# Prompt attention inner loop reordered: diagonal score blocks first, causal mask moved after the exponential, value products batched per unit, row-maximum pass done in tile pairs, with bank, ring and filler budgets re-split

A Trainium2 kernel in Tile, reviewed for correctness before it was run.

## The reference

~~~python
import jax, jax.numpy as jnp
from jax import lax
import numpy as np
D_MODEL = 1024
BATCH = 1
SEQ = 2048
DEPTH = 1
DEC_BATCH = 8
DEC_SEQ = 1
PAST_LEN = 512
PAGE_SIZE = 128
D_MIX = D_MODEL
D_ATT = D_MIX // 2
D_CHK = D_MIX - D_ATT
HEAD_DIM = 64
N_HEADS = D_ATT // HEAD_DIM
CHUNK = 128
CH_GROUP = 128
N_GROUPS = D_CHK // CH_GROUP
Q_BLOCK = 128
EPS = 1e-6
SCALE = HEAD_DIM ** -0.5
SPLIT_IDX = (D_ATT, 2 * D_ATT, 3 * D_ATT, 3 * D_ATT + N_HEADS, 4 * D_ATT + N_HEADS,
             4 * D_ATT + N_HEADS + D_CHK, 4 * D_ATT + N_HEADS + 2 * D_CHK)
D_IN = 4 * D_ATT + N_HEADS + 3 * D_CHK
kernel_name = 'hymba_fox_chunk_gmlp_decode_step'
def rms_norm(x, g):
    xf = x.astype(jnp.float32)
    y = xf * lax.rsqrt(jnp.mean(xf * xf, axis=-1, keepdims=True) + EPS)
    return (y * g.astype(jnp.float32)).astype(x.dtype)
def branch_inputs(x, g_norm, w_in, b_f, g_q, g_k, g_v):
    B, S, _ = x.shape
    h = rms_norm(x, g_norm)
    p = h @ w_in
    q, k, v, fz, za, u, gv, zc = jnp.split(p, SPLIT_IDX, axis=-1)
    q = rms_norm(q.reshape(B, S, N_HEADS, HEAD_DIM), g_q)
    k = rms_norm(k.reshape(B, S, N_HEADS, HEAD_DIM), g_k)
    v = v.reshape(B, S, N_HEADS, HEAD_DIM)
    logf = jax.nn.log_sigmoid((fz + b_f).astype(jnp.float32))
    u = u.reshape(B, S, N_GROUPS, CH_GROUP)
    gv = rms_norm(gv.reshape(B, S, N_GROUPS, CH_GROUP), g_v.reshape(N_GROUPS, CH_GROUP))
    return q, k, v, logf, za, u, gv, zc
def fox_prompt(q, k, v, logf):
    f32 = jnp.float32
    B, S, H, Dh = q.shape
    c = jnp.cumsum(logf, axis=1).transpose(0, 2, 1)
    kf = k.astype(f32)
    vf = v.astype(f32)
    qf = q.astype(f32)
    pos_k = jnp.arange(S)
    def block(i):
        start = i * Q_BLOCK
        qb = lax.dynamic_slice_in_dim(qf, start, Q_BLOCK, axis=1)
        cb = lax.dynamic_slice_in_dim(c, start, Q_BLOCK, axis=2)
        s = jnp.einsum('bqhd,bkhd->bhqk', qb, kf) * SCALE
        s = s + cb[:, :, :, None] - c[:, :, None, :]
        pos_q = start + jnp.arange(Q_BLOCK)
        s = jnp.where(pos_k[None, :] <= pos_q[:, None], s, -jnp.inf)
        pr = jax.nn.softmax(s, axis=-1)
        return jnp.einsum('bhqk,bkhd->bqhd', pr, vf)
    o = lax.map(block, jnp.arange(S // Q_BLOCK))
    return o.transpose(1, 0, 2, 3, 4).reshape(B, S, H, Dh)
def fox_sample(q, k, v, logf, k_past, v_past, logf_past):
    f32 = jnp.float32
    P = k_past.shape[1]
    T = q.shape[1]
    kk = jnp.concatenate([k_past.astype(f32), k.astype(f32)], axis=1)
    vv = jnp.concatenate([v_past.astype(f32), v.astype(f32)], axis=1)
    c = jnp.cumsum(jnp.concatenate([logf_past.astype(f32), logf], axis=1), axis=1).transpose(0, 2, 1)
    s = jnp.einsum('bqhd,bkhd->bhqk', q.astype(f32), kk) * SCALE
    s = s + c[:, :, P:, None] - c[:, :, None, :]
    mask = jnp.arange(P + T)[None, :] <= (P + jnp.arange(T))[:, None]
    s = jnp.where(mask, s, -jnp.inf)
    pr = jax.nn.softmax(s, axis=-1)
    return jnp.einsum('bhqk,bkhd->bqhd', pr, vv)
def chunk_mix(gv, w_s, b_s):
    B, S, G, C = gv.shape
    n = -(-S // CHUNK)
    vp = jnp.pad(gv, ((0, 0), (0, n * CHUNK - S), (0, 0), (0, 0))).reshape(B, n, CHUNK, G, C)
    w = w_s * jnp.tril(jnp.ones((CHUNK, CHUNK), w_s.dtype))
    s = jnp.einsum('gts,bnsgc->bntgc', w, vp) + b_s.T[None, None, :, :, None]
    return s.reshape(B, n * CHUNK, G, C)[:, :S]
def merge(x, attn, za, mix, u, zc, w_out):
    B, S, _ = x.shape
    a = attn.astype(x.dtype).reshape(B, S, D_ATT) * jax.nn.silu(za)
    m = (u * mix.astype(x.dtype)).reshape(B, S, D_CHK) * jax.nn.silu(zc)
    return x + jnp.concatenate([a, m], axis=-1) @ w_out
def setup_inputs(seed: int = 0) -> dict:
    key = jax.random.key(seed)
    ks = jax.random.split(key, 16)
    f32 = jnp.float32
    n_pages = PAST_LEN // PAGE_SIZE
    n_used = DEC_BATCH * n_pages
    n_phys = n_used + (n_used + 3) // 4
    nrm = jax.random.normal
    x_prompt = nrm(ks[0], (BATCH, SEQ, D_MODEL), f32)
    x_sample = nrm(ks[1], (DEC_BATCH, DEC_SEQ, D_MODEL), f32)
    cache_k = nrm(ks[2], (DEPTH, n_phys, PAGE_SIZE, N_HEADS, HEAD_DIM), f32)
    cache_v = nrm(ks[3], (DEPTH, n_phys, PAGE_SIZE, N_HEADS, HEAD_DIM), f32)
    cache_logf = jax.nn.log_sigmoid(3.0 + nrm(ks[4], (DEPTH, n_phys, PAGE_SIZE, N_HEADS), f32))
    page_table = jax.random.permutation(ks[5], n_phys)[:n_used].reshape(DEC_BATCH, n_pages).astype(jnp.int32)
    g_norm = 1.0 + 0.02 * nrm(ks[6], (DEPTH, D_MODEL), f32)
    w_in = nrm(ks[7], (DEPTH, D_MODEL, D_IN), f32) * D_MODEL ** -0.5
    b_f = 3.0 + 0.5 * nrm(ks[8], (DEPTH, N_HEADS), f32)
    g_q = 1.0 + 0.02 * nrm(ks[9], (DEPTH, HEAD_DIM), f32)
    g_k = 1.0 + 0.02 * nrm(ks[10], (DEPTH, HEAD_DIM), f32)
    g_v = 1.0 + 0.02 * nrm(ks[11], (DEPTH, D_CHK), f32)
    w_s = nrm(ks[12], (DEPTH, N_GROUPS, CHUNK, CHUNK), f32) * CHUNK ** -0.5
    b_s = 1.0 + 0.1 * nrm(ks[13], (DEPTH, N_GROUPS, CHUNK), f32)
    w_out = nrm(ks[14], (DEPTH, D_MIX, D_MODEL), f32) * D_MIX ** -0.5
    return {'x_prompt': x_prompt, 'x_sample': x_sample, 'cache_k': cache_k, 'cache_v': cache_v,
            'cache_logf': cache_logf, 'page_table': page_table, 'g_norm': g_norm, 'w_in': w_in,
            'b_f': b_f, 'g_q': g_q, 'g_k': g_k, 'g_v': g_v, 'w_s': w_s, 'b_s': b_s, 'w_out': w_out}
def reference(x_prompt, x_sample, cache_k, cache_v, cache_logf, page_table, g_norm, w_in,
              b_f, g_q, g_k, g_v, w_s, b_s, w_out):
    DB = x_sample.shape[0]
    P = page_table.shape[1] * PAGE_SIZE
    xp, xs = x_prompt, x_sample
    kp_l, vp_l, lp_l, ks_l, vs_l, ls_l, gs_l = [], [], [], [], [], [], []
    for l in range(DEPTH):
        q, k, v, logf, za, u, gv, zc = branch_inputs(xp, g_norm[l], w_in[l], b_f[l], g_q[l], g_k[l], g_v[l])
        attn = fox_prompt(q, k, v, logf)
        mix = chunk_mix(gv, w_s[l], b_s[l])
        xp = merge(xp, attn, za, mix, u, zc, w_out[l])
        kp_l.append(k); vp_l.append(v); lp_l.append(logf)
        q2, k2, v2, logf2, za2, u2, gv2, zc2 = branch_inputs(xs, g_norm[l], w_in[l], b_f[l], g_q[l], g_k[l], g_v[l])
        k_past = cache_k[l][page_table].reshape(DB, P, N_HEADS, HEAD_DIM)
        v_past = cache_v[l][page_table].reshape(DB, P, N_HEADS, HEAD_DIM)
        logf_past = cache_logf[l][page_table].reshape(DB, P, N_HEADS)
        attn2 = fox_sample(q2, k2, v2, logf2, k_past, v_past, logf_past)
        mix2 = chunk_mix(gv2, w_s[l], b_s[l])
        xs = merge(xs, attn2, za2, mix2, u2, zc2, w_out[l])
        ks_l.append(k2); vs_l.append(v2); ls_l.append(logf2); gs_l.append(gv2)
    k_prompt = jnp.stack(kp_l); v_prompt = jnp.stack(vp_l); logf_prompt = jnp.stack(lp_l)
    k_sample = jnp.stack(ks_l); v_sample = jnp.stack(vs_l); logf_sample = jnp.stack(ls_l)
    gv_sample = jnp.stack(gs_l)
    return (xp, xs, k_prompt, v_prompt, logf_prompt, k_sample, v_sample, logf_sample, gv_sample)
_drawn_inputs = setup_inputs
def setup_inputs(seed=0):
    import zlib
    import numpy as np
    out = dict(_drawn_inputs(seed))
    spreads = {}
    factors = {'cache_logf': 3.08, 'g_norm': 2.721, 'g_q': 25.047, 'g_v': 7.463}
    for name, (base, spread) in spreads.items():
        noise = np.random.default_rng([zlib.crc32(name.encode()), seed]).standard_normal(out[name].shape)
        drawn = base * np.exp(spread * noise) if base else spread * noise
        out[name] = __import__('jax').numpy.asarray(drawn.astype(out[name].dtype))
    for name, factor in factors.items():
        out[name] = (out[name] * factor).astype(out[name].dtype)
    return out
~~~

## The kernel before

This version passed the check below.

Parts that the change does not touch are left out, as marked.

~~~python
from contextlib import ExitStack
from itertools import chain
import concourse.bass as bass
import concourse.tile as tile
from concourse import bass_utils, mybir
from concourse.masks import make_identity
from concourse._compat import with_exitstack
F32 = mybir.dt.float32
F32R = mybir.dt.float32r
BF16 = mybir.dt.bfloat16
I32 = mybir.dt.int32
AF = mybir.ActivationFunctionType
ALU = mybir.AluOpType
AX = mybir.AxisListType
PSUM = bass.MemoryType.PSUM
DRAM = bass.MemoryType.DRAM
P = 128
SEQ = 2048
D = 1024
KT = D // P
NT = SEQ // P
NH = 8
HD = 64
NG = 4
EPS = 1e-6
SCALE = HD ** -0.5
BIG = 1e30
DB = 8
NPG = 4
D_IN = 3592
OQ, OK, OV, OF = 0, 512, 1024, 1536
OZA, OU, OGV, OZC = 1544, 2056, 2568, 3080
NCP = 2
FILL = 0.50
FILL7 = 0.95
FLAG = 7000.0
WOLAG = 9000.0
WOSTEP = 1500.0
OLAG = 9000.0
GTLAG = 8000.0
STLAG = 5000.0
STLAST = 2500.0
SLAG = 3000.0
LAG = 6400.0
AVB = 8
WK = 11
FGAP = 1500.0
NSC = 2
NTP = 3
NAV = 2
UNITS = [(h, c) for h in range(6) for c in range(4)] + [(6, 0), (6, 1), (6, 2), (7, 0), (6, 3), (7, 1), (7, 2), (7, 3)]
AHEAD = 0.8
QLEAD = 6
PRE = 1.2
DEC = (3300, 15000, 26000, 14000)
DSTART = 1
DGATE = 6000.0
OAHEAD = 3
KORDER = (4, 5, 6, 7, 0, 1, 2, 3)
WOENG = ('act',)
OFIRST = 2
PAIRS = (14,)
KSTART = 8
PACE = 800.0
SSTART = 10000.0
NBET = 2
GLAG = 2500.0
RLAG = 2800.0
LAG2 = [0.0] * 14 + [1500.0, 6000.0]
TLAG = 1300.0
TLAG0 = 1300.0
ACLAG = 5000.0
@with_exitstack
def hymba_step(ctx, tc, x_prompt, x_sample, cache_k, cache_v, cache_logf, page_table, g_norm, w_in,
# ... lines 75 to 95 left out
    const = ctx.enter_context(tc.tile_pool(name="const", bufs=1))
    big = ctx.enter_context(tc.tile_pool(name="big", bufs=16))
    med = ctx.enter_context(tc.tile_pool(name="med", bufs=11))
    wk = ctx.enter_context(tc.tile_pool(name="wk", bufs=WK))
    sm = ctx.enter_context(tc.tile_pool(name="sm", bufs=12))
    dr = ctx.enter_context(tc.tile_pool(name="dr", bufs=1, space=DRAM))
    cnt = [0]
    def tname(t):
        cnt[0] += 1
        return f"{t}_{cnt[0]}"
    def s8(dt=F32, t="s8"):
        return big.tile([P, 2048], dt, tag="s8", name=tname(t))
    def s4(dt=F32, t="s4"):
        return med.tile([P, D], dt, tag="s4", name=tname(t))
    def raw2():
        return med.tile([P, 512], F32, tag="raw", bufs=3, name=tname("raw"))
    def s2(dt=F32, t="s2"):
        return wk.tile([P, 512], dt, tag="t2", name=tname(t))
    def small(n):
        return sm.tile([P, 8], F32, tag="sm", name=tname("sm"))[:, :n]
    pool_of = {}
    def bank(tag, n=512):
        pool, bufs = pool_of[tag]
        return pool.tile([P, n], F32, tag=tag, bufs=bufs, name=tname(tag))
    class Pe:
# ... lines 121 to 125 left out
    def pe(ns):
        Pe.clock += ns
    def later(ns, fn):
        Pe.given += 1
        Pe.waiting.append((Pe.clock + ns, Pe.given, fn))
        Pe.waiting.sort(key=lambda w_: w_[:2])
    def give():
        seen, last = len(nc.cur_bb.bb.instructions), Pe.last
        Pe.waiting.pop(0)[2]()
        for i in nc.cur_bb.bb.instructions[seen:] if last is not None else ():
            if i.engine != mybir.EngineType.PE:
                tc.add_manual_dep(i, last.name, mybir.DependencyInfo(mybir.DependencyClass.NoSync,
                                                                     mybir.DependencyReason.DATA), reason="given late")
    def pump(all_=False):
        while Pe.waiting and (all_ or Pe.waiting[0][0] <= Pe.clock):
            give()
        if not all_ and Pe.clock >= Pe.side:
# ... lines 143 to 145 left out
        if not all_ and Pe.clock >= Pe.decode:
            Pe.decode = Pe.clock + (next(Pe.steps, None) or 1e12)
    def mm(out, lhsT, rhs, start, stop, ns):
        Pe.last = nc.tensor.matmul(out, lhsT, rhs, start=start, stop=stop).ins
        pe(ns)
# ... lines 151 to 154 left out
    zero1 = const.tile([P, 1], F32, name="zero1")
    nc.vector.memset(zero1, 0.0)
    nc.scalar.activation(sm.tile([P, 8], F32, tag="sm", name="junk0")[:, :1], zero1, AF.Square, bias=zero1)
    ident = const.tile([P, P], F32, name="ident")
    make_identity(nc, ident)
    identb = const.tile([P, P], BF16, name="identb")
# ... lines 161 to 165 left out
    maskb = const.tile([P, 2, P], BF16, name="maskb")
# ... lines 167 to 172 left out
    mhalf = const.tile([P, 8], F32, name="mhalf")
    nc.gpsimd.memset(mhalf, -0.5)
    pt_sb = const.tile([1, DB * NPG], I32, name="pt_sb")
    gT = const.tile([P, KT], F32, name="gT")
    nc.scalar.dma_start(gT, g_norm[0].rearrange("(k p) -> p k", p=P), allow_slow_non_contiguous=True)
    gqk = const.tile([P, 2, HD], F32, name="gqk")
    bfb = const.tile([P, NH], F32, name="bfb")
    gvT = const.tile([P, NG], F32, name="gvT")
    bsb = const.tile([P, NG, P], F32, name="bsb")
    w00 = const.tile([DB, NG], F32, name="w00")
    fz_all = const.tile([P, NT, NH], F32, name="fz_all")
    last = const.tile([NH, 4], F32, name="last")
    wst = s4(F32R, "wst").rearrange("s (g t) -> s g t", g=NG)
    hTs = const.tile([P, KT, 40], F32R, name="hTs")
    qk_hi = dr.tile([2 * 512, SEQ], F32, name="qk_hi")
    qk_lo = dr.tile([2 * 512, SEQ], F32, name="qk_lo")
    v_st = dr.tile([NH, P, NT, HD], F32, name="v_st")
    mixT = dr.tile([512, SEQ], F32, name="mixT")
    gm = dr.tile([NT, P, KT, P], F32, name="gm")
    zT = dr.tile([512, SEQ], F32, name="zT")
    aT = dr.tile([512, SEQ], F32, name="aT")
    kx = dr.tile([NH, 4, SEQ], F32, name="kx")
    rT = dr.tile([NH, SEQ], F32, name="rT")
    p_s = dr.tile([DB, D_IN], F32, name="p_s")
    q_s = dr.tile([DB, 512], F32, name="q_s")
    kept = dr.tile([P, 512], F32, name="kept")
    mrow = dr.tile([NH, 2, SEQ], F32, name="mrow")
    tiny = dr.tile([3, DB, NH], F32, name="tiny")
    def rstd_of(ss, n, rows, inv_n):
# ... lines 202 to 204 left out
        return r
    def split(hi, lo, src, eng):
        if eng == "act":
            nc.scalar.copy(hi, src)
# ... lines 209 to 212 left out
        nc.vector.tensor_tensor(lo, src, hi.bitcast(F32), op=ALU.subtract)
    def split_weights(hi, lo, src, g, eng):
        if eng == "act":
            nc.scalar.activation(hi, src, AF.Copy, scale=g)
# ... lines 217 to 257 left out
    def norm_tile(xa, xv, rows=P):
        nc.sync.dma_start(xv, xa)
        junk = wk.tile([P, D], BF16, tag="t2", name=tname("junk"))[:rows]
# ... lines 261 to 384 left out
    def gv_tile(unit, i):
# ... lines 386 to 408 left out
        later(LAG + LAG2[i], mix)
    def feat_steps(po, unit, f0, cp):
        for k in range(KT):
            wh, wl = unit[k]
# ... lines 413 to 418 left out
    def twice_silu(po):
# ... lines 420 to 422 left out
        return sz
    def cols_of(t, f, cp):
        return t[f * P:(f + 1) * P, cp * 512:(cp + 1) * 512]
    def gm_of(k, c):
        return gm[4 * c:4 * c + 4, :, k].rearrange("j p t -> p j t")
    def by_tiles(t):
        return t.rearrange("p (j t) -> p j t", j=4)
    def u_steps(unit, f0, f, cp, tag, mx):
        nc.sync.dma_start(mx, cols_of(mixT, f, cp))
        po = bank(tag)
        yield from feat_steps(po, unit, f0, cp)
        nc.vector.scalar_tensor_tensor(mx, mx, 0.5, po, op0=ALU.mult, op1=ALU.mult)
    def zc_steps(unit, f0, f, cp, tag, mx):
        po = bank(tag)
        yield from feat_steps(po, unit, f0, cp)
        sz = twice_silu(po)
        nc.gpsimd.tensor_tensor(mx, mx, sz, op=ALU.mult)
        nc.sync.dma_start(gm_of(4 + f, cp), by_tiles(mx))
    def za_steps(unit, f0, f, cp, tag):
        po = bank(tag)
        yield from feat_steps(po, unit, f0, cp)
        nc.sync.dma_start(cols_of(zT, f, cp), twice_silu(po))
    def gates():
# ... lines 446 to 452 left out
        steps = log_sigmoid(lf, fz_all.rearrange("p n h -> p (n h)"), P, NT * NH, lambda n: s2(t="lsig")[:, :n])
        def step():
            if next(steps, 1) is None:
                later(GLAG, step)
# ... lines 457 to 477 left out
    B = DB
    BH = DB * NH
    am_s = dr.tile([B, D], F32, name="am_s")
    z_s = dr.tile([B, 512], F32, name="z_s")
    o_s = dr.tile([B, NPG, NH * 576], F32, name="o_s")
# ... lines 483 to 626 left out
    def decode_out():
# ... lines 628 to 636 left out
        nc.sync.dma_start(zb, z_s)
        xys = s4(t="xys")[:B]
        nc.sync.dma_start(xys, xs)
        yield
        nc.vector.tensor_tensor(a2.rearrange("p (n d) -> p n d", n=NH), v_.rearrange("p (n d) -> p n d", n=NH),
                                prs.unsqueeze(2).to_broadcast([B, NH, HD]), op=ALU.mult)
        nc.vector.tensor_reduce(ob, o4.rearrange("b (g f) -> b f g", g=NPG), axis=AX.X, op=ALU.add)
        nc.vector.tensor_tensor(a2, a2, ob, op=ALU.add)
        nc.vector.scalar_tensor_tensor(a2, a2, 0.5, zb, op0=ALU.mult, op1=ALU.mult)
        yield
        yield from out_sample(am, xys)
    def out_sample(am, xys):
        pt = bank("tp")
        for k in range(KT):
            transpose(pt[:, k * B:(k + 1) * B], am[:, k * P:(k + 1) * P], ident[:B, :B])
        p3 = pt[:, :KT * B].rearrange("p (k t) -> p k t", k=KT)
        amT = s2(F32R, "amTs")[:, :KT * 40].rearrange("p (k t) -> p k t", k=KT)
# ... lines 654 to 656 left out
        for f in range(2):
            po = bank("sc")
            for k in range(KT):
                wh, wl = wo_hl[k, f]
                mm(po[:40], amT[:, k], wh, k == 0, False, 216)
                mm(po[:40], amT[:, k], wl, False, k == KT - 1, 216)
            t = s2(t="so")[:B]
            nc.scalar.copy(t, po[32:32 + B])
            nc.vector.tensor_tensor(t, t, po[:B], op=ALU.add)
            xf = xys[:, f * 512:(f + 1) * 512]
            nc.vector.tensor_tensor(xf, t, xf, op=ALU.add)
        nc.sync.dma_start(ys, xys)
    def fill_weights(o, pair=None):
        hi, lo = (t.rearrange("p (k f) -> p k f", k=KT) for t in pair or (s4(F32R, "fh"), s4(F32R, "fl")))
        got = []
        def halves(half, raw):
            for k in range(4):
                kk = 4 * half + k
                nc.gpsimd.tensor_scalar(raw[:, k], raw[:, k], gT[:, kk:kk + 1], 0.0, op0=ALU.mult, op1=ALU.add)
            sl = slice(4 * half, 4 * half + 4)
            nc.gpsimd.tensor_scalar(hi[:, sl], raw, 1.0, 0.0, op0=ALU.mult, op1=ALU.add)
            nc.gpsimd.tensor_tensor(lo[:, sl], raw, hi[:, sl].bitcast(F32), op=ALU.subtract)
            got.extend((hi[:, k], lo[:, k]) for k in range(4 * half, 4 * half + 4))
        for half in range(2):
            raw = raw2().rearrange("p (k f) -> p k f", k=4)
            nc.sync.dma_start(raw, w[half * 512:(half + 1) * 512, o:o + P].rearrange("(k p) f -> p k f", p=P))
            later(FLAG * (1 + half), lambda half=half, raw=raw: halves(half, raw))
        return got
    first = []
    def filler():
        jobs = [(o + f * P, f) for f in range(4) for o in (OZA, OU, OZC)] if NCP < 4 else []
        nxt = first.pop()
        mxs = {}
        units = []
        for n, (o, f) in enumerate(jobs):
            units.append(nxt)
            if n + 1 < len(jobs):
                nxt = fill_weights(jobs[n + 1][0])
            if n + 2 >= len(jobs):
                continue
            unit = units.pop()
            while len(unit) < KT:
                yield -1
            for cp in range(NCP, 4):
                if n % 3 == 0:
                    yield from za_steps(unit, 0, f, cp, "fl")
                elif n % 3 == 1:
                    mxs[cp] = s2(t="mxu")
                    yield from u_steps(unit, 0, f, cp, "fl", mxs[cp])
                else:
                    yield from zc_steps(unit, 0, f, cp, "fl", mxs.pop(cp))
                yield 0
        while min(len(unit) for unit in units) < KT:
            yield -1
        for cp in range(NCP, 4):
            mx = s2(t="mxu")
            yield from u_steps(units[0], 0, f, cp, "fl", mx)
            yield 0
            yield from zc_steps(units[1], 0, f, cp, "fl", mx)
            if cp == 3:
                break
            yield 0
            while "k1" not in heads.get(NH - 1, {}):
                yield -1
            load_out_weights(0)
    def fillers():
        yield from filler()
        load_out_weights(1)
        yield from out_tiles()
    fgen = fillers()
    debt, hold = [0.0], [0.0]
    def fill(ns):
        debt[0] += ns
        while debt[0] > 0 and Pe.clock >= hold[0]:
            got = next(fgen, None)
            if got is None or got < 0:
                debt[0] = 0.0
                return
            if got == 0:
                hold[0] = Pe.clock + FGAP
            debt[0] -= got
    def load_keys(h):
        k2 = s8(F32R, "k2")
        b = 512 + h * HD
        nc.sync.dma_start(k2[:HD].bitcast(F32), qk_hi[b:b + HD])
        nc.sync.dma_start(k2[HD:HD + 4].bitcast(F32), kx[h])
        return dict(h=h, k2=k2)
    def load_values(hd):
        k1 = s8(F32R, "k1")
        h = hd["h"]
        b = 512 + h * HD
        nc.sync.dma_start(k1[:HD].bitcast(F32), qk_hi[b:b + HD])
        nc.sync.dma_start(k1[HD:].bitcast(F32), qk_lo[b:b + HD])
        vst = s4(t="vst").rearrange("p (n e) -> p n e", e=HD)
        nc.sync.dma_start(vst, v_st[h])
        hd.update(k1=k1, vst=vst)
    def pieces(nk):
        n = (nk + 511) // 512
        if nk % n == 0 and (nk // n) % 2 == 0 and nk // n >= 256:
            return [(a * (nk // n), nk // n) for a in range(n)]
        return [(a * 512, min(512, nk - a * 512)) for a in range(n)]
    def load_queries(h, c):
        while (h, c) not in shifted:
            if next(mgen, None) is None:
                give()
            pump()
        t = s4(F32R, "q2")
        a, cs = h * HD, slice(c * 512, (c + 1) * 512)
        nc.sync.dma_start(t[:HD, :512].bitcast(F32), qk_hi[a:a + HD, cs])
# ... lines 766 to 769 left out
        return t
    def load_hi(h, c):
        t = s4(F32R, "q1")
        a, cs = h * HD, slice(c * 1024, (c + 1) * 1024)
        nc.sync.dma_start(t[:HD].bitcast(F32), qk_hi[a:a + HD, cs])
        nc.sync.dma_start(t[HD:HD + 2].bitcast(F32), kx[h, 2:4, cs])
        return t
    def maxima(hd):
        h = hd["h"]
        nxt = qhi.pop() if qhi else load_hi(h, 0)
        for c in range(2):
            q = nxt
            for i in range(8 * c, 8 * c + 8):
                if i == 2:
                    nxt = load_hi(h, 1)
                if i == 10 and h + 1 < NH:
                    qhi.append(load_hi(h + 1, 0))
                cut = pieces((i + 1) * P)
                if i % 4 == 0:
                    part = sm.tile([P, 4, len(cut)], F32, tag="mn", bufs=3, name=tname("mn"))
                for n, (c0, m) in enumerate(cut):
                    sp = bank("tp")[:, :m]
                    end = n == len(cut) - 1
                    mm(sp, q[:HD + 2, (i % 8) * P:(i % 8 + 1) * P], hd["k2"][:HD + 2, c0:c0 + m], True, not end,
                       max(m, 256) * 0.422)
                    if end:
                        mm(sp[:, m - P:], identb, maskb[:, 0], False, True, 56)
                    nc.vector.tensor_reduce(part[:, i % 4, n:n + 1], sp, axis=AX.X, op=ALU.min)
                    yield m * 0.422
                if i % 4 == 3:
                    shifts(h, i // 4, part)
    shifted = set()
    qhi = []
    def shifts(h, c, part):
        mx = sm.tile([P, 2, 4], F32R, tag="mx", bufs=2, name=tname("mx"))
        if c:
            m4 = small(4)
            nc.vector.tensor_reduce(m4, part, axis=AX.X, op=ALU.min)
        else:
            m4 = part[:, :, 0]
        nc.vector.tensor_scalar(mx[:, 0], m4, -1.0, None, op0=ALU.mult)
        nc.vector.scalar_tensor_tensor(mx[:, 1], m4, -1.0, mx[:, 0].bitcast(F32), op0=ALU.mult, op1=ALU.subtract)
        def turn():
            pt = bank("tp")
            transpose(pt[:8, :P], mx.rearrange("p r n -> p (r n)").bitcast(F32), ident)
            t = s2(t="mt")[:8, :P]
            nc.scalar.copy(t, pt[:8, :P])
            def store():
                for r in range(2):
                    nc.sync.dma_start(mrow[h, r, c * 512:(c + 1) * 512].rearrange("(n p) -> n p", p=P), t[4 * r:4 * r + 4])
                shifted.add((h, c))
            later(3500, store)
        later(SLAG, turn)
    avq = []
    def run_av(keep):
        while len(avq) > keep:
            avq.pop(0)()
    due = {}
    nt = [0]
    qload = {}
    def flush(slot, fn=None):
        if slot in due and fn in (None, due[slot]):
            due.pop(slot)()
    def values(at):
        h, c = UNITS[at]
        hd, q, acc, st = heads[h], qload.pop((h, c)), accs[at % 2], {}
        for kt in range(4 * c + 4):
            if kt == max(0, 4 * c + 4 - QLEAD) and at + 1 < len(UNITS):
                qload[UNITS[at + 1]] = load_queries(*UNITS[at + 1])
            n0 = max(0, kt - 4 * c) * P
            ns = max(512 - n0, 256) * 0.422
            sp = bank("sc")
            ks = slice(kt * P, (kt + 1) * P)
            mm(sp[:, n0:], hd["k1"][:, ks], q[:, n0:512], True, False, ns)
            if kt >= 4 * c:
                mm(sp[:, n0:n0 + P], identb, maskb[:, 1], False, False, 56)
            mm(sp[:, n0:], hd["k2"][:HD + 4, ks], q[:HD + 4, 512 + n0:], False, True, ns)
            if kt == 0:
                flush(at % 2)
            p = ring[nt[0] % len(ring)]
            nt[0] += 1
            nc.scalar.activation(p[:, n0:], sp[:, n0:], AF.Exp, bias=zero1, scale=-1.0)
            if kt == 0 or kt == 2 and c:
                p0 = p
            elif kt == 1:
                if n0:
                    nc.gpsimd.memset(p[:, :n0], 0.0)
                    n0 = 0
                nc.gpsimd.tensor_tensor(acc, p0, p, op=ALU.add)
            elif kt == 3 and c:
                nc.vector.tensor_tensor(accd, p0, p, op=ALU.add)
            elif kt % 4 == 3 and kt < 4 * c:
                nc.vector.tensor_tensor(accd, accd, p, op=ALU.add)
            else:
                nc.gpsimd.tensor_tensor(acc[:, n0:], acc[:, n0:], p[:, n0:], op=ALU.add)
                if kt == 4 * c + 1:
                    nc.gpsimd.tensor_tensor(acc, acc, accd, op=ALU.add)
            def step(kt=kt, p=p, n0=n0, acc=acc, c=c, st=st, at=at):
                if kt == 0:
                    st["av"] = bank("av")
                av, fin = st["av"], kt == 4 * c + 3
                e = kt % 2
                mm(av[e * HD:(e + 1) * HD, n0:], hd["vst"][:, kt], p[:, n0:], kt < 2, kt >= 4 * c + 2,
                   (512 - n0) * 0.844)
                if fin:
                    t = s2(t="at")
                    nc.scalar.copy(t[:HD], av[HD:])
                    nc.vector.tensor_tensor(t[:HD], t[:HD], av[:HD], op=ALU.add)
                    later(STLAG if h < NH - 2 else STLAST, lambda: nc.sync.dma_start(aT[h * HD:(h + 1) * HD, c * 512:(c + 1) * 512], t[:HD]))
                    def add_up():
                        pt = bank("tp")
                        for j in range(4):
                            transpose(pt[:, j * P:(j + 1) * P], acc[:, j * P:(j + 1) * P], ident)
                        rs = small(4)
                        nc.vector.tensor_reduce(rs, pt.rearrange("p (j k) -> p j k", j=4), axis=AX.X, op=ALU.add)
                        nc.vector.reciprocal(rs, rs)
                        def done():
                            pt = bank("tp")
                            transpose(pt[:4, :P], rs, ident)
                            t = s2(t="rt")[:4, :P]
                            nc.scalar.copy(t, pt[:4, :P])
                            def store():
                                nc.sync.dma_start(rT[h, c * 512:(c + 1) * 512].rearrange("(n p) -> n p", p=P), t)
                                if h % 2:
                                    later(STLAST, lambda: gate(h // 2, c))
                            later(STLAG if h < NH - 2 else STLAST, store)
                        later(2000, done)
                    due[at % 2] = add_up
                    later(ACLAG, lambda: flush(at % 2, add_up))
            avq.append(step)
            if kt % AVB == AVB - 1 or kt == 4 * c + 3:
                run_av(0)
            yield 2 * ns + (512 - n0) * 0.844
    MT = 17408 * 0.422
    VT = 17408 * 0.422 * 4
    heads = {}
    def all_maxima():
        for h in range(NH):
            yield from maxima(heads[h])
            if h + 1 < NH:
                load_values(heads[h + 1])
    wo_hl = {}
    def load_out_weights(f):
        tiles = []
        def load(n, k):
            if n % 2 == 0:
                tiles.append(s8(F32R, "wo"))
            t = tiles[-1]
            hi, lo = (t[:, (2 * (n % 2) + r) * 512:(2 * (n % 2) + r + 1) * 512] for r in range(2))
            raw = raw2()
            nc.sync.dma_start(raw, wo[k * P:(k + 1) * P, f * 512:(f + 1) * 512])
            def parts():
                split(hi, lo, raw, WOENG[n % len(WOENG)])
                wo_hl[k, f] = hi, lo
            later(WOLAG, parts)
        for n, k in enumerate(KORDER):
            later(n * WOSTEP, lambda n=n, k=k: load(n, k))
    def gate(k, c):
        a, z, r = s2(t="ga"), s2(t="gz"), s2(t="gr")
        cs = slice(c * 512, (c + 1) * 512)
        nc.sync.dma_start(z, cols_of(zT, k, c))
        nc.sync.dma_start(a, cols_of(aT, k, c))
        for o in range(2):
            nc.sync.dma_start(r[o * HD:(o + 1) * HD], rT[2 * k + o, cs].partition_broadcast(HD))
        def products():
            nc.gpsimd.tensor_tensor(z, z, r, op=ALU.mult)
            nc.vector.scalar_tensor_tensor(a, a, 0.5, z, op0=ALU.mult, op1=ALU.mult)
            later(STLAG if k < NH // 2 - 1 else STLAST, stores)
        def stores():
            nc.sync.dma_start(gm_of(k, c), by_tiles(a))
            if k == NH // 2 - 1:
                finished[0] += 1
                for i in range(OFIRST if finished[0] == 1 else 0):
                    prepare(i)
        later(GTLAG, products)
    def out_inputs(i):
        g, xy = s4(t="g"), s4(t="xy")
        nc.sync.dma_start(g, gm[i].rearrange("p k t -> p (k t)"))
        nc.sync.dma_start(xy, x[i * P:(i + 1) * P])
        got = {}
        def parts():
            am = s8(F32R, "am")
            hi, lo = (am[:, r * D:(r + 1) * D] for r in range(2))
            split(hi, lo, g, "act")
            hi, lo = (t.rearrange("p (k t) -> p k t", k=KT) for t in (hi, lo))
            got.update(hi=hi, lo=lo, xy=xy)
        later(OLAG, parts)
        return got
    def out_products(i, hi, lo, xy, tags):
        for f in range(2):
            fs = slice(f * 512, (f + 1) * 512)
            po = bank(tags[f])
            for n, k in enumerate(KORDER):
                wh, wl = wo_hl[k, f]
                mm(po, hi[:, k], wh, n == 0, False, 216)
                mm(po, hi[:, k], wl, False, False, 216)
                mm(po, lo[:, k], wh, False, n == KT - 1, 216)
                yield 648
            nc.vector.tensor_tensor(xy[:, fs], xy[:, fs], po, op=ALU.add)
# ... lines 969 to 973 left out
    finished = [0]
    ins = {}
    def prepare(i):
        if i < NT and i not in ins and finished[0] > i // 4:
            ins[i] = out_inputs(i)
    last_phase = [False]
    def out_tiles():
        gs = None
        for i in range(NT):
            while i not in ins or not ins[i] or len(wo_hl) < 2 * KT:
                prepare(i)
                if last_phase[0]:
                    give()
                else:
                    yield -1
            for n in range(1, OAHEAD + 1):
                prepare(i + n)
            if i == 8:
                for _ in Pe.steps:
                    pass
                while decoded[0] < B:
                    give()
                gs = decode_out()
            if gs is not None and i < 12:
                next(gs, None)
            yield from out_products(i, **ins.pop(i), tags=("sc", "av") if last_phase[0] else ("fl", "fl"))
    mgen = all_maxima()
    mdone = [0.0]
    SEGS = [[(0, 384)], [(384, 384)], [(768, 384)], [(1152, 392)],
            [(OGV, 512)], [(OU, 256), (OZC, 256)], [(OU + 256, 256), (OZC + 256, 256)], [(OZA, 512)]]
    WID = [sum(m for _, m in s) for s in SEGS]
    order = [3, 0, 1, 2, 4, 5, 6, 7]
    with ExitStack() as p1:
        psa = p1.enter_context(tc.tile_pool(name="psa", bufs=2, space=PSUM, reuse_waits="tile"))
        pool_of.update(acc=(psa, 4), tp=(psa, 2), pm=(psa, 2))
        normd = {0: norm_prompt(0)}
        raws = [s8(t="wraw") for _ in range(2)]
        units = {order[0]: load_unit(SEGS[order[0]], [raws[k // 4][:, (k % 4) * 512:(k % 4 + 1) * 512]
                                                      for k in range(KT)],
                                     lambda: turn_tile(0, normd.pop(0)))}
        normd[1] = norm_prompt(1)
        nc.sync.dma_start(pt_sb, page_table.rearrange("b n -> (b n)").unsqueeze(0))
# ... lines 1016 to 1018 left out
        nc.sync.dma_start(bfb, b_f[0].partition_broadcast(P))
        nc.sync.dma_start(gvT, g_v[0].rearrange("(g c) -> c g", g=NG), allow_slow_non_contiguous=True)
        nc.sync.dma_start(bsb.rearrange("p g t -> p (g t)"),
                            b_s[0].rearrange("g t -> (g t)").partition_broadcast(P))
        nc.sync.dma_start(w00, w_s[0][:, 0, 0].partition_broadcast(DB), allow_slow_non_contiguous=True)
        wsr = s2(t="wsr")
        wsr3 = wsr.rearrange("t (g s) -> t g s", g=NG)
        nc.gpsimd.dma_start(wsr3, w_s[0].rearrange("g t s -> t g s"))
        nc.gpsimd.affine_select(wsr3, wsr3, pattern=[[0, NG], [-1, P]], compare_op=ALU.is_ge, fill=0.0,
                                base=0, channel_multiplier=1)
        def mix_weights():
            wsp = bank("tp")
            for g in range(NG):
                transpose(wsp[:, g * P:(g + 1) * P], wsr[:, g * P:(g + 1) * P], ident)
            wsp3 = wsp.rearrange("s (g t) -> s g t", g=NG)
            split(wst[:, :, :P], wst[:, :, P:], wsp3, "act")
        for pos, u in enumerate(order):
            unit = units.pop(u)
            nxt = order[pos + 1] if pos + 1 < len(order) else None
            group = []
            if u <= 4:
                for i in range(NT):
                    if pos == 0:
                        if i + 2 < NT:
                            normd[i + 2] = norm_prompt(i + 2)
                        if i + 1 == NT - 1:
                            pump(all_=True)
                            turn_tile(i + 1, normd.pop(i + 1))
                        elif i + 1 < NT - 1:
                            later(TLAG if i else TLAG0, lambda i=i: turn_tile(i + 1, normd.pop(i + 1)))
                        if i == 2:
                            mix_weights()
                            sample = norm_tile(xs, s4(t="xt")[:DB], DB)
                            later(20000, lambda: turn_sample(sample))
                    group.append(qkv_tile(u, unit, i) if u <= 3 else gv_tile(unit, i))
                    if i == NT - 2:
                        group.insert(0, sample_products(unit, WID[u], SEGS[u]))
                    if u == 4 and i == KSTART:
                        Pe.decode, Pe.steps = Pe.clock, chain(decode_qk(), decode_scores())
                    if i not in (PAIRS if pos else (NT - 2,)):
                        together(*group)
                        group = []
                    if i == (NT - 2 if pos == 0 else 7):
                        units[nxt] = load_unit(SEGS[nxt])
                if u == 3:
                    gates()
            else:
                for cp in range(NCP):
                    for f in range(2):
                        if u < 7:
                            mx = s2(t="mxu")
                            of = 2 * (u - 5) + f
                            group = [u_steps(unit, f * P, of, cp, "acc", mx),
                                     zc_steps(unit, 256 + f * P, of, cp, "acc", mx)]
                        else:
                            group = [za_steps(unit, g * P, g, cp, "acc") for g in (2 * f, 2 * f + 1)]
                        if cp == NCP - 1 and f == 1:
                            group.insert(0, sample_products(unit, WID[u], SEGS[u]))
                        together(*group)
                    if u == 7 and cp == 0:
                        heads[0] = load_keys(0)
                        load_values(heads[0])
                        fw = s8(F32R, "fw")
                        first.append(fill_weights(OZA, (fw[:, :D], fw[:, D:])))
                        Pe.side = Pe.clock + SSTART
                    if cp == 0 and nxt is not None:
                        units[nxt] = load_unit(SEGS[nxt])
        for _ in Pe.steps:
            pass
        pump(all_=True)
    seen = len(nc.cur_bb.bb.instructions)
    psb = ctx.enter_context(tc.tile_pool(name="psb", bufs=1, space=PSUM, reuse_waits="tile"))
    pool_of.update(sc=(psb, NSC), tp=(psb, NTP), av=(psb, NAV), fl=(psb, 1))
    ring = []
    for t in [s8(t="p"), s8(t="p"), s4(t="p")]:
        ring += [t[:, a:a + 512] for a in range(0, t.shape[1], 512)]
    accs = [s2(t="acc") for _ in range(2)]
    accd = s2(t="accd")
    Pe.side = 1e12
    while mdone[0] < AHEAD * MT:
        c = next(mgen)
        mdone[0] += c
        fill(c * PRE)
        pump()
    qload[UNITS[0]] = load_queries(*UNITS[0])
    vdone = 0.0
    for at, (h, c) in enumerate(UNITS):
        if c == 0 and h < NH - 1:
            heads[h + 1] = load_keys(h + 1)
        if (h, c) == (DSTART, 0):
            Pe.decode, Pe.steps = Pe.clock, chain(decode_gate(), decode_attention())
        dose = FILL if at < len(UNITS) - 3 else FILL7
        for v in values(at):
            vdone += v
            fill(v * dose)
            pump()
            while mdone[0] / MT < min(vdone / VT + AHEAD, NH):
                m = next(mgen, None)
                if m is None:
                    mdone[0] = NH * MT
                    break
                mdone[0] += m
                fill(m * dose)
                pump()
    run_av(0)
    hold[0] = 0.0
    last_phase[0] = True
    for _ in fgen:
        pump()
    last = None
    for i in list(nc.cur_bb.bb.instructions)[seen:]:
        if i.engine == mybir.EngineType.PE:
            last = i
        elif i.engine == mybir.EngineType.SP and last is not None:
            tc.add_manual_dep(i, last.name, mybir.DependencyInfo(mybir.DependencyClass.NoSync,
                                                                 mybir.DependencyReason.DATA), reason="given late")
_INS = ['x_prompt', 'x_sample', 'cache_k', 'cache_v', 'cache_logf', 'page_table', 'g_norm', 'w_in',
        'b_f', 'g_q', 'g_k', 'g_v', 'w_s', 'b_s', 'w_out']
_OUTS = [((1, 2048, 1024), 'float32'), ((8, 1, 1024), 'float32'), ((1, 1, 2048, 8, 64), 'float32'),
         ((1, 1, 2048, 8, 64), 'float32'), ((1, 1, 2048, 8), 'float32'), ((1, 8, 1, 8, 64), 'float32'),
         ((1, 8, 1, 8, 64), 'float32'), ((1, 8, 1, 8), 'float32'), ((1, 8, 1, 4, 128), 'float32')]
def kernel(**inputs):
    import numpy as _np
    import concourse.bacc as _bacc
    import concourse.tile as _tile
    from concourse import mybir as _mybir
    from concourse.bass_utils import run_bass_kernel_spmd as _run
    nc = _bacc.Bacc("TRN2", target_bir_lowering=False, num_devices=1)
    arrays, args = {}, []
    for name in _INS:
        a = _np.ascontiguousarray(inputs[name])
        arrays[f"in_{name}_dram"] = a
        args.append(nc.dram_tensor(f"in_{name}_dram", a.shape, _mybir.dt.from_np(a.dtype), kind="ExternalInput").ap())
    for i, (shape, dtype) in enumerate(_OUTS):
        dt = _mybir.dt.from_np(_np.dtype(dtype))
        args.append(nc.dram_tensor(f"out_{i}_dram", shape, dt, kind="ExternalOutput").ap())
    with _tile.TileContext(nc, schedule_with_timeline_sim=True) as tc:
        hymba_step(tc, *args)
    r = _run(nc, [arrays], core_ids=[0])
    return tuple(r.results[0][f"out_{i}_dram"] for i in range(len(_OUTS)))
~~~

## The change

Each attention unit now computes all its score blocks, diagonal ones first, and then issues every value product back to back from an 18-slot ring of exponentials. The causal mask leaves TensorE: GpSimd `affine_select` zeroes the upper triangle after Exp. The row-maximum pass handles two query tiles at a time, so both mask products are issued back to back. Three of four column panels are projected in the first phase, and the SBUF this frees goes to the larger ring; the third score bank takes the place of the second `av` bank.

~~~diff
--- before.py
+++ after.py
@@ -29,10 +29,10 @@
 NPG = 4
 D_IN = 3592
 OQ, OK, OV, OF = 0, 512, 1024, 1536
 OZA, OU, OGV, OZC = 1544, 2056, 2568, 3080
-NCP = 2
-FILL = 0.50
+NCP = 3
+FILL = 0.27
 FILL7 = 0.95
 FLAG = 7000.0
 WOLAG = 9000.0
 WOSTEP = 1500.0
@@ -41,14 +41,13 @@
 STLAG = 5000.0
 STLAST = 2500.0
 SLAG = 3000.0
 LAG = 6400.0
-AVB = 8
 WK = 11
 FGAP = 1500.0
-NSC = 2
+NSC = 3
 NTP = 3
-NAV = 2
+NAV = 1
 UNITS = [(h, c) for h in range(6) for c in range(4)] + [(6, 0), (6, 1), (6, 2), (7, 0), (6, 3), (7, 1), (7, 2), (7, 3)]
 AHEAD = 0.8
 QLEAD = 6
 PRE = 1.2
@@ -712,17 +711,11 @@
             mx = s2(t="mxu")
             yield from u_steps(units[0], 0, f, cp, "fl", mx)
             yield 0
             yield from zc_steps(units[1], 0, f, cp, "fl", mx)
-            if cp == 3:
-                break
-            yield 0
-            while "k1" not in heads.get(NH - 1, {}):
-                yield -1
-            load_out_weights(0)
     def fillers():
         yield from filler()
-        load_out_weights(1)
+        load_out_weights(0)
         yield from out_tiles()
     fgen = fillers()
     debt, hold = [0.0], [0.0]
     def fill(ns):
@@ -778,26 +771,35 @@
         h = hd["h"]
         nxt = qhi.pop() if qhi else load_hi(h, 0)
         for c in range(2):
             q = nxt
-            for i in range(8 * c, 8 * c + 8):
+            for i in range(8 * c, 8 * c + 8, 2):
                 if i == 2:
                     nxt = load_hi(h, 1)
                 if i == 10 and h + 1 < NH:
                     qhi.append(load_hi(h + 1, 0))
-                cut = pieces((i + 1) * P)
                 if i % 4 == 0:
-                    part = sm.tile([P, 4, len(cut)], F32, tag="mn", bufs=3, name=tname("mn"))
-                for n, (c0, m) in enumerate(cut):
-                    sp = bank("tp")[:, :m]
-                    end = n == len(cut) - 1
-                    mm(sp, q[:HD + 2, (i % 8) * P:(i % 8 + 1) * P], hd["k2"][:HD + 2, c0:c0 + m], True, not end,
-                       max(m, 256) * 0.422)
-                    if end:
-                        mm(sp[:, m - P:], identb, maskb[:, 0], False, True, 56)
-                    nc.vector.tensor_reduce(part[:, i % 4, n:n + 1], sp, axis=AX.X, op=ALU.min)
-                    yield m * 0.422
-                if i % 4 == 3:
+                    part = sm.tile([P, 4, i // 4 + 1], F32, tag="mn", bufs=3, name=tname("mn"))
+                cuts = [pieces((j + 1) * P) for j in (i, i + 1)]
+                ends = []
+                for j, cut in zip((i, i + 1), (cuts[0], cuts[1][::-1])):
+                    for (c0, m) in cut:
+                        n = cuts[j - i].index((c0, m))
+                        end = n == len(cut) - 1
+                        sp = bank("tp")[:, :m]
+                        mm(sp, q[:HD + 2, (j % 8) * P:(j % 8 + 1) * P], hd["k2"][:HD + 2, c0:c0 + m], True, not end,
+                           max(m, 256) * 0.422)
+                        if end:
+                            ends.append((sp, m, j, n))
+                            if j > i:
+                                for (sp, m_, _, _) in ends:
+                                    mm(sp[:, m_ - P:], identb, maskb[:, 0], False, True, 56)
+                                for (sp, _, j_, n_) in ends:
+                                    nc.vector.tensor_reduce(part[:, j_ % 4, n_:n_ + 1], sp, axis=AX.X, op=ALU.min)
+                        else:
+                            nc.vector.tensor_reduce(part[:, j % 4, n:n + 1], sp, axis=AX.X, op=ALU.min)
+                        yield m * 0.422
+                if i % 4 == 2:
                     shifts(h, i // 4, part)
     shifted = set()
     qhi = []
     def shifts(h, c, part):
@@ -819,12 +821,8 @@
                     nc.sync.dma_start(mrow[h, r, c * 512:(c + 1) * 512].rearrange("(n p) -> n p", p=P), t[4 * r:4 * r + 4])
                 shifted.add((h, c))
             later(3500, store)
         later(SLAG, turn)
-    avq = []
-    def run_av(keep):
-        while len(avq) > keep:
-            avq.pop(0)()
     due = {}
     nt = [0]
     qload = {}
     def flush(slot, fn=None):
@@ -832,75 +830,84 @@
             due.pop(slot)()
     def values(at):
         h, c = UNITS[at]
         hd, q, acc, st = heads[h], qload.pop((h, c)), accs[at % 2], {}
-        for kt in range(4 * c + 4):
-            if kt == max(0, 4 * c + 4 - QLEAD) and at + 1 < len(UNITS):
+        seq = [*range(4 * c, 4 * c + 4), *range(4 * c)]
+        ps = {}
+        for pos, kt in enumerate(seq):
+            if pos == max(0, 4 * c + 4 - QLEAD) and at + 1 < len(UNITS):
                 qload[UNITS[at + 1]] = load_queries(*UNITS[at + 1])
             n0 = max(0, kt - 4 * c) * P
             ns = max(512 - n0, 256) * 0.422
             sp = bank("sc")
             ks = slice(kt * P, (kt + 1) * P)
             mm(sp[:, n0:], hd["k1"][:, ks], q[:, n0:512], True, False, ns)
-            if kt >= 4 * c:
-                mm(sp[:, n0:n0 + P], identb, maskb[:, 1], False, False, 56)
             mm(sp[:, n0:], hd["k2"][:HD + 4, ks], q[:HD + 4, 512 + n0:], False, True, ns)
-            if kt == 0:
+            if pos == 0:
                 flush(at % 2)
             p = ring[nt[0] % len(ring)]
             nt[0] += 1
             nc.scalar.activation(p[:, n0:], sp[:, n0:], AF.Exp, bias=zero1, scale=-1.0)
-            if kt == 0 or kt == 2 and c:
-                p0 = p
-            elif kt == 1:
-                if n0:
+            if kt >= 4 * c:
+                d = p[:, n0:n0 + P]
+                nc.gpsimd.affine_select(d, d, pattern=[[1, P]], compare_op=ALU.is_ge, fill=0.0, base=0,
+                                        channel_multiplier=-1)
+                if c == 0 and kt == 1:
                     nc.gpsimd.memset(p[:, :n0], 0.0)
                     n0 = 0
-                nc.gpsimd.tensor_tensor(acc, p0, p, op=ALU.add)
-            elif kt == 3 and c:
-                nc.vector.tensor_tensor(accd, p0, p, op=ALU.add)
-            elif kt % 4 == 3 and kt < 4 * c:
-                nc.vector.tensor_tensor(accd, accd, p, op=ALU.add)
-            else:
-                nc.gpsimd.tensor_tensor(acc[:, n0:], acc[:, n0:], p[:, n0:], op=ALU.add)
-                if kt == 4 * c + 1:
-                    nc.gpsimd.tensor_tensor(acc, acc, accd, op=ALU.add)
-            def step(kt=kt, p=p, n0=n0, acc=acc, c=c, st=st, at=at):
-                if kt == 0:
-                    st["av"] = bank("av")
-                av, fin = st["av"], kt == 4 * c + 3
-                e = kt % 2
-                mm(av[e * HD:(e + 1) * HD, n0:], hd["vst"][:, kt], p[:, n0:], kt < 2, kt >= 4 * c + 2,
-                   (512 - n0) * 0.844)
-                if fin:
-                    t = s2(t="at")
-                    nc.scalar.copy(t[:HD], av[HD:])
-                    nc.vector.tensor_tensor(t[:HD], t[:HD], av[:HD], op=ALU.add)
-                    later(STLAG if h < NH - 2 else STLAST, lambda: nc.sync.dma_start(aT[h * HD:(h + 1) * HD, c * 512:(c + 1) * 512], t[:HD]))
-                    def add_up():
-                        pt = bank("tp")
-                        for j in range(4):
-                            transpose(pt[:, j * P:(j + 1) * P], acc[:, j * P:(j + 1) * P], ident)
-                        rs = small(4)
-                        nc.vector.tensor_reduce(rs, pt.rearrange("p (j k) -> p j k", j=4), axis=AX.X, op=ALU.add)
-                        nc.vector.reciprocal(rs, rs)
-                        def done():
-                            pt = bank("tp")
-                            transpose(pt[:4, :P], rs, ident)
-                            t = s2(t="rt")[:4, :P]
-                            nc.scalar.copy(t, pt[:4, :P])
-                            def store():
-                                nc.sync.dma_start(rT[h, c * 512:(c + 1) * 512].rearrange("(n p) -> n p", p=P), t)
-                                if h % 2:
-                                    later(STLAST, lambda: gate(h // 2, c))
-                            later(STLAG if h < NH - 2 else STLAST, store)
-                        later(2000, done)
-                    due[at % 2] = add_up
-                    later(ACLAG, lambda: flush(at % 2, add_up))
-            avq.append(step)
-            if kt % AVB == AVB - 1 or kt == 4 * c + 3:
-                run_av(0)
+            ps[kt] = p, n0
+            sums(c, kt, ps, acc)
             yield 2 * ns + (512 - n0) * 0.844
+        av = bank("av")
+        for kt in range(4 * c + 4):
+            p, n0 = ps.pop(kt)
+            e = kt % 2
+            mm(av[e * HD:(e + 1) * HD, n0:], hd["vst"][:, kt], p[:, n0:], kt < 2, kt >= 4 * c + 2, (512 - n0) * 0.844)
+        t = s2(t="at")
+        nc.scalar.copy(t[:HD], av[HD:])
+        nc.vector.tensor_tensor(t[:HD], t[:HD], av[:HD], op=ALU.add)
+        later(STLAG if h < NH - 2 else STLAST,
+              lambda: nc.sync.dma_start(aT[h * HD:(h + 1) * HD, c * 512:(c + 1) * 512], t[:HD]))
+        def add_up():
+            pt = bank("tp")
+            for j in range(4):
+                transpose(pt[:, j * P:(j + 1) * P], acc[:, j * P:(j + 1) * P], ident)
+            rs = small(4)
+            nc.vector.tensor_reduce(rs, pt.rearrange("p (j k) -> p j k", j=4), axis=AX.X, op=ALU.add)
+            nc.vector.reciprocal(rs, rs)
+            def done():
+                pt = bank("tp")
+                transpose(pt[:4, :P], rs, ident)
+                t = s2(t="rt")[:4, :P]
+                nc.scalar.copy(t, pt[:4, :P])
+                def store():
+                    nc.sync.dma_start(rT[h, c * 512:(c + 1) * 512].rearrange("(n p) -> n p", p=P), t)
+                    if h % 2:
+                        later(STLAST, lambda: gate(h // 2, c))
+                later(STLAG if h < NH - 2 else STLAST, store)
+            later(2000, done)
+        due[at % 2] = add_up
+        later(ACLAG, lambda: flush(at % 2, add_up))
+    def sums(c, kt, ps, acc):
+        def add(t, a, b, n0=0, eng=nc.gpsimd):
+            eng.tensor_tensor(t[:, n0:], a[:, n0:], b[:, n0:], op=ALU.add)
+        if c == 0:
+            if kt == 1:
+                add(acc, ps[0][0], ps[1][0])
+            elif kt > 1:
+                add(acc, acc, *ps[kt])
+        elif kt == 0:
+            add(acc, ps[4 * c][0], ps[0][0])
+            for j in range(4 * c + 1, 4 * c + 4):
+                add(acc, acc, *ps[j])
+        elif kt == 3:
+            add(accd, ps[2][0], ps[3][0], eng=nc.vector)
+        elif kt < 4 * c and kt % 4 == 3:
+            add(accd, accd, ps[kt][0], eng=nc.vector)
+        elif kt < 4 * c and kt != 2:
+            add(acc, acc, ps[kt][0])
+        if c and kt == 4 * c - 1:
+            add(acc, acc, accd)
     MT = 17408 * 0.422
     VT = 17408 * 0.422 * 4
     heads = {}
     def all_maxima():
@@ -995,9 +1002,9 @@
                     give()
                 gs = decode_out()
             if gs is not None and i < 12:
                 next(gs, None)
-            yield from out_products(i, **ins.pop(i), tags=("sc", "av") if last_phase[0] else ("fl", "fl"))
+            yield from out_products(i, **ins.pop(i), tags=("sc", "sc") if last_phase[0] else ("fl", "fl"))
     mgen = all_maxima()
     mdone = [0.0]
     SEGS = [[(0, 384)], [(384, 384)], [(768, 384)], [(1152, 392)],
             [(OGV, 512)], [(OU, 256), (OZC, 256)], [(OU + 256, 256), (OZC + 256, 256)], [(OZA, 512)]]
@@ -1089,9 +1096,9 @@
     seen = len(nc.cur_bb.bb.instructions)
     psb = ctx.enter_context(tc.tile_pool(name="psb", bufs=1, space=PSUM, reuse_waits="tile"))
     pool_of.update(sc=(psb, NSC), tp=(psb, NTP), av=(psb, NAV), fl=(psb, 1))
     ring = []
-    for t in [s8(t="p"), s8(t="p"), s4(t="p")]:
+    for t in [s8(t="p") for _ in range(4)] + [s4(t="p")]:
         ring += [t[:, a:a + 512] for a in range(0, t.shape[1], 512)]
     accs = [s2(t="acc") for _ in range(2)]
     accd = s2(t="accd")
     Pe.side = 1e12
@@ -1106,8 +1113,10 @@
         if c == 0 and h < NH - 1:
             heads[h + 1] = load_keys(h + 1)
         if (h, c) == (DSTART, 0):
             Pe.decode, Pe.steps = Pe.clock, chain(decode_gate(), decode_attention())
+        if (h, c) == (NH - 2, 1):
+            load_out_weights(1)
         dose = FILL if at < len(UNITS) - 3 else FILL7
         for v in values(at):
             vdone += v
             fill(v * dose)
@@ -1119,9 +1128,8 @@
                     break
                 mdone[0] += m
                 fill(m * dose)
                 pump()
-    run_av(0)
     hold[0] = 0.0
     last_phase[0] = True
     for _ in fgen:
         pump()
~~~

## The check

The check is the build for the chip, then a run in the instruction-level simulator with its race detector on. The run must end, and the outputs must be finite and agree with the reference within bounds. The ways it can end:

A. it passes
B. a data race: two accesses to the same memory (SBUF, PSUM or DRAM) that nothing orders, a PSUM bank conflict among them
C. a semaphore race: a wait that different increments can meet, or an increment or clear that is not ordered with a wait and can change what the wait sees
D. deadlock or hang: instructions wait on each other for ever, whether the build finds the cycle, the simulator stops, or the run times out
E. NaN or inf turns up in an output or on the way
F. wrong values: finite, but they differ from the reference by more than the check allows
G. a read of memory that was never written or still holds another tile's data, or an access out of bounds
H. the build refuses the kernel: no space, an operand or instruction that the hardware rules do not allow, or a check of the builder such as low-precision accumulation
I. the chip stops the program with an error

## The review, before the run

**Ring of exponentials.** The ring has 4×4 + 2 = 18 slots. A `c == 3` unit keeps 16 live until its value products, so it never wraps onto itself. The next unit's third Exp reuses a slot whose value product and sums were emitted earlier, so Tile orders the write after those reads. Safe.

**Row sums.**
- For c = 0, kt 0+1 form `acc` after the memset of `p[:, :n0]`; kt 2 and 3 add from their own `n0`.
- For c = 2, `acc` takes 8, 0, 9, 10, 11, 1, 4, 5, 6 and `accd` takes 2, 3, 7. `accd` is folded in at kt = 7.
- For c = 1, `accd` is folded in at kt = 3.
- Every block is counted once. `flush(at % 2)` at `pos == 0` precedes the first write to the reused `acc`.

**Value bank.** `start` is `kt < 2`, with even and odd kt on partitions 0–63 and 64–127, which are different quadrants. Both first products cover all 512 columns. One `av` buffer is enough, because its copy and add are emitted before the next unit's products. The code after the last `yield` still runs when the `for` loop exhausts the generator, so dropping `run_av(0)` loses nothing.

**PSUM.** 3 + 3 + 1 + 1 = 8 banks.

**Maxima pairs.** Reversing the second list makes the two `end` pieces adjacent. `part` is `i // 4 + 1` wide, which equals the piece count for all four rows, and `shifts` at `i % 4 == 2` follows row i+1. At most two `tp` banks are pending, which fits phase one's two buffers. A pending mask product does not need the partner's data.

**Suspension across the pool change.** The first `end` bank is now held across a `yield`. Phase one also advances `mgen`, from the `psa` pool. If the generator stops on yield 1, 3, 6, 10, 15, 21, 28 or 36 when `psa` closes, its mask product and reduction touch a tile of a closed pool. With `NCP = 3` roughly 25 to 34 pieces run there, depending on pacing lines not shown. Most stopping points are clean, but this is not closed by a line of code.

**SBUF slots.**
- Ring +2 is offset by two fewer 8 KiB `hT` tiles if each panel takes two; that allocation is not shown.
- Late peak: ring 4 + heads 6 and 7 (4) + output weights 8 = 16 of 16.
- The `am` tiles appear after the gate of (7,0), about 22 µs of PE clock later, when head 6 should be finished. That leaves two slots. A third `am` waits for `out_products(0)`, which does not depend on it. Tight, but not circular.

**Filler progress.** Twelve jobs × 5.2 µs ≈ 62 µs, against about 79 µs granted at 0.27. Panel 3 of `zT` for gate k needs job 3k, and about 3.8(k+1) jobs are done by then. The read follows the write.

**Mask after Exp (least trusted).** The row shift still covers allowed keys only, but future keys now reach Exp unmasked. With `g_q` scaled by 25, scores have a standard deviation near 25. Forget-gate drift adds roughly 0.3 per key, up to about 40 across a block. For query 0, whose shift is its single allowed score, excesses above 88 are likely, so Exp yields inf in the upper triangle. `affine_select` selects rather than multiplies: element (key p, query j) stays where j − p ≥ 0 and becomes 0.0 otherwise. Both the sums and the value products read after it, and its output is finite. The risk is a simulator that objects to a non-finite Exp result in itself. The PSUM page of the Trainium skill describes accumulation by written bits. The two remaining score products, start then accumulate over the same `n0:` range, agree with it.

**Other operands.** `affine_select` works on an SBUF slice, so GpSimd never touches PSUM. `is_ge` with `fill=0.0` is as already used on `wsr3`, with the signs of the pattern and of `channel_multiplier` reversed. Different summation order is harmless in fp32.

Chances: A 0.62, B 0.02, C 0.01, D 0.06, E 0.16, F 0.04, G 0.05, H 0.04, I 0.00.

Forecast: A

## The result

The version produced NaN or inf.

~~~text
NonfiniteError: dt.float32@sc_1102_6630_set:[[512, 128], [1, 512]]_acted has 16 nonfinite elements, 0.0244140625%
~~~

## The repair

A later version passed the same check. Against the failing version:

~~~diff
--- before.py
+++ after.py
@@ -825,44 +825,47 @@
     due = {}
     nt = [0]
     qload = {}
     def flush(slot, fn=None):
         if slot in due and fn in (None, due[slot]):
             due.pop(slot)()
     def values(at):
         h, c = UNITS[at]
         hd, q, acc, st = heads[h], qload.pop((h, c)), accs[at % 2], {}
-        seq = [*range(4 * c, 4 * c + 4), *range(4 * c)]
-        ps = {}
-        for pos, kt in enumerate(seq):
-            if pos == max(0, 4 * c + 4 - QLEAD) and at + 1 < len(UNITS):
-                qload[UNITS[at + 1]] = load_queries(*UNITS[at + 1])
-            n0 = max(0, kt - 4 * c) * P
-            ns = max(512 - n0, 256) * 0.422
-            sp = bank("sc")
-            ks = slice(kt * P, (kt + 1) * P)
-            mm(sp[:, n0:], hd["k1"][:, ks], q[:, n0:512], True, False, ns)
-            mm(sp[:, n0:], hd["k2"][:HD + 4, ks], q[:HD + 4, 512 + n0:], False, True, ns)
-            if pos == 0:
+        groups = [(4 * c, 4 * c + 1), (4 * c + 2, 4 * c + 3)] + [(kt,) for kt in range(4 * c)]
+        ps, pos = {}, 0
+        for kts in groups:
+            todo = []
+            for kt in kts:
+                if pos == max(0, 4 * c + 4 - QLEAD) and at + 1 < len(UNITS):
+                    qload[UNITS[at + 1]] = load_queries(*UNITS[at + 1])
+                pos += 1
+                n0 = max(0, kt - 4 * c) * P
+                todo.append((kt, bank("sc"), n0, max(512 - n0, 256) * 0.422, slice(kt * P, (kt + 1) * P)))
+            for kt, sp, n0, ns, ks in todo:
+                mm(sp[:, n0:], hd["k1"][:, ks], q[:, n0:512], True, False, ns)
+            for kt, sp, n0, ns, ks in todo if kts[0] >= 4 * c else ():
+                mm(sp[:, n0:n0 + P], identb, maskb[:, 1], False, False, 56)
+            for kt, sp, n0, ns, ks in todo:
+                mm(sp[:, n0:], hd["k2"][:HD + 4, ks], q[:HD + 4, 512 + n0:], False, True, ns)
+            if kts[0] == 4 * c:
                 flush(at % 2)
-            p = ring[nt[0] % len(ring)]
-            nt[0] += 1
-            nc.scalar.activation(p[:, n0:], sp[:, n0:], AF.Exp, bias=zero1, scale=-1.0)
-            if kt >= 4 * c:
-                d = p[:, n0:n0 + P]
-                nc.gpsimd.affine_select(d, d, pattern=[[1, P]], compare_op=ALU.is_ge, fill=0.0, base=0,
-                                        channel_multiplier=-1)
+            for kt, sp, n0, ns, ks in todo:
+                p = ring[nt[0] % len(ring)]
+                nt[0] += 1
+                nc.scalar.activation(p[:, n0:], sp[:, n0:], AF.Exp, bias=zero1, scale=-1.0)
                 if c == 0 and kt == 1:
                     nc.gpsimd.memset(p[:, :n0], 0.0)
                     n0 = 0
-            ps[kt] = p, n0
-            sums(c, kt, ps, acc)
-            yield 2 * ns + (512 - n0) * 0.844
+                ps[kt] = p, n0
+                sums(c, kt, ps, acc)
+            for kt, sp, n0, ns, ks in todo:
+                yield 2 * ns + (512 - n0) * 0.844
         av = bank("av")
         for kt in range(4 * c + 4):
             p, n0 = ps.pop(kt)
             e = kt % 2
             mm(av[e * HD:(e + 1) * HD, n0:], hd["vst"][:, kt], p[:, n0:], kt < 2, kt >= 4 * c + 2, (512 - n0) * 0.844)
         t = s2(t="at")
         nc.scalar.copy(t[:HD], av[HD:])
         nc.vector.tensor_tensor(t[:HD], t[:HD], av[:HD], op=ALU.add)
         later(STLAG if h < NH - 2 else STLAST,
~~~

## Why

**The lines.** The change removes `mm(sp[:, n0:n0 + P], identb, maskb[:, 1], False, False, 56)` from the score group. It masks after the exponential instead, with `nc.gpsimd.affine_select(d, d, ...)`. Between the two stands `nc.scalar.activation(p[:, n0:], sp[:, n0:], AF.Exp, bias=zero1, scale=-1.0)`, which now sees raw scores for keys that the query may not attend to.

**Why those scores overflow.** The row shift comes from `maxima`, which still adds `maskb[:, 0]` before its `ALU.min` reduction. So the shift is the best score over allowed keys only, and only allowed keys are held at or below about zero in the exponent. For a future key k > j the exponent is s(j,k) + c(j) − c(k) − m(j), and the shift does not bound it.

- `g_q` is scaled by 25.047 and both q and k are normalised, so a score has a standard deviation near 25 · 8 / 8 = 25.
- c falls along the sequence, so c(j) − c(k) is positive for future keys. It is roughly 0.3 per key.
- Query 0 has one allowed key, so its shift is that single score. Take −40 for it, +30 for key 64 and 20 for the forget term: the exponent is 90. Exp in fp32 overflows near 88.7.

**Matching the message.** The name ends in `_acted`, and the tile is `sc`, the bank that Exp reads. Sixteen of 128 × 512 = 65536 elements is 0.0244140625%. The printed pattern is 512 wide, so `n0` is 0. Earlier blocks (`kt < 4 * c`) also have `n0` = 0, but all their keys are allowed and the shift bounds them. That leaves the first diagonal block of a unit, `kt == 4 * c`, at the keys that come after their query. The run stops on the Exp result, before `affine_select` can replace anything.

**The repair.** The deciding lines put `mm(sp[:, n0:n0 + P], identb, maskb[:, 1], False, False, 56)` back between the `k1` and `k2` products of diagonal blocks, and remove `affine_select`. The definition of `maskb` is left out, but the earlier version used the same product and passed. Future keys again get a large penalty before Exp and come out as zero. This cures the fault, because no infinity is formed.

The rest is arrangement: `groups` pairing two diagonal blocks, the `todo` list, the two mask products issued side by side, and the moved `yield`. A smaller repair keeps the failing loop, restores the one `mm` line, under its `if kt >= 4 * c:`, before the `k2` product and drops `affine_select` (not run).

The repair leaves `maxima`, the 18-slot ring, `sums`, the batched value products and the bank counts as they were, and passes. The fault therefore lay in the masking inside `values`, not in those.

**Not settled.** The evidence does not show which head and unit `sc_1102` belongs to, or whether the sixteen elements lie in one query. The unit with c = 0 is the likeliest, because its first queries have the fewest allowed keys. No run shows whether the outputs would have been right without the stop.

## On a chip

Not settled by anything shown. The scalar engine pages of the Trainium skill say that large inputs take a saturation cubic and that Exp of +Inf gives +Inf, but not what a finite argument past 88.7 gives. If `affine_select` truly replaces the excluded elements, any infinities would be gone before any sum or value product reads them and only the checker objects; if it multiplied by a zero mask, any infinity would become NaN and reach the outputs.

## The review in hindsight

The review named the cause and chose another letter. It wrote that "excesses above 88 are likely, so Exp yields inf in the upper triangle", called that place the least trusted, and gave E 0.16.

The sentence that follows is about data flow, and nothing shown contradicts it: "Both the sums and the value products read after it, and its output is finite." It does not show that an infinity in the Exp result itself passes the check. The review did see that question, "a simulator that objects to a non-finite Exp result in itself", but gave it too little weight, and that is what went wrong. The outcomes listed with the check count an infinity "on the way", so a likely infinity in an instruction's result should have outweighed every other suspicion.

The code gave the same warning. The earlier version placed the mask product ahead of Exp, and `maxima` kept its mask, so the shift was not taken over the newly exposed keys.

The worry over a mask product held across the pool change did not come true: the repaired version keeps those `maxima` lines and passes.

## What to carry to other kernels

When a mask moves from before an exponential to after it, ask whether the row shift was taken over masked or unmasked scores. A shift over allowed keys bounds only allowed keys, so work out the largest exponent of an excluded one from the input scales, starting with the row that has the fewest allowed keys. In this check a non-finite result of one instruction ended the run, although the code was written to overwrite it in the next.
